# Start-up reordering: first FFN weight chunks loaded and split earlier, the last ahead-of-time modulation load cut in two, and modulation products moved inside the first FFN pair

A Trainium2 kernel in raw Bass, reviewed for correctness before it was run.

## The reference

~~~python
import math
import jax, jax.numpy as jnp
from jax import lax
import numpy as np
D_MODEL = 1024
BATCH = 1
SEQ = 512
DEPTH = 1
DEC_BATCH = 8
DEC_SEQ = 8
PAST_LEN = 2048
PAGE_SIZE = 128
HEAD_DIM = 64
MIX_WIDTH = D_MODEL
A_WIDTH = MIX_WIDTH // 2
B_WIDTH = MIX_WIDTH - A_WIDTH
A_HEADS = A_WIDTH // HEAD_DIM
B_HEADS = B_WIDTH // (2 * HEAD_DIM)
B_VDIM = 2 * HEAD_DIM
DILATIONS = ((128, 1), (512, 4), (2048, 16))
WINDOW_MAX = 2048
BAND_BLOCK = 128
D_FF = ((8 * D_MODEL // 3 + 127) // 128) * 128
ROPE_THETA = 10000.0
LN_EPS = 1e-5
RMS_EPS = 1e-5
DEEPNORM_ALPHA = (2.0 * DEPTH) ** 0.25
DEEPNORM_BETA = (8.0 * DEPTH) ** -0.25
FFN_RES = 0.5
N_ADA = 9
QKV_SPLITS = (A_WIDTH, 2 * A_WIDTH, 3 * A_WIDTH,
              3 * A_WIDTH + 2 * B_HEADS * HEAD_DIM,
              3 * A_WIDTH + 4 * B_HEADS * HEAD_DIM)
QKV_WIDTH = 3 * A_WIDTH + 4 * B_HEADS * HEAD_DIM + B_HEADS * B_VDIM
kernel_name = "hybrid_dilated_diff_attn_decoder_step"
def layer_norm(x, g, b):
    xf = x.astype(jnp.float32)
    mu = jnp.mean(xf, -1, keepdims=True)
    var = jnp.mean(jnp.square(xf - mu), -1, keepdims=True)
    y = (xf - mu) * lax.rsqrt(var + LN_EPS)
    return (y * g.astype(jnp.float32) + b.astype(jnp.float32)).astype(x.dtype)
def rope(x, pos):
    e = x.shape[-1]
    inv = ROPE_THETA ** (-jnp.arange(0, e, 2, dtype=jnp.float32) / e)
    ang = pos.astype(jnp.float32)[:, None] * inv[None, :]
    shape = (pos.shape[0],) + (1,) * (x.ndim - 3) + (e // 2,)
    cos = jnp.cos(ang).reshape(shape)
    sin = jnp.sin(ang).reshape(shape)
    xf = x.astype(jnp.float32)
    x1, x2 = xf[..., : e // 2], xf[..., e // 2:]
    return jnp.concatenate([x1 * cos - x2 * sin, x2 * cos + x1 * sin], -1).astype(x.dtype)
def swiglu(h, w_in, w_out):
    g, u = jnp.split(h @ w_in, 2, axis=-1)
    return (jax.nn.silu(g) * u) @ w_out
def project_heads(h, w_qkv, pos):
    b, L = h.shape[0], h.shape[1]
    aq, ak, av, bq, bk, bv = jnp.split(h @ w_qkv, list(QKV_SPLITS), axis=-1)
    aq = rope(aq.reshape(b, L, A_HEADS, HEAD_DIM), pos)
    ak = rope(ak.reshape(b, L, A_HEADS, HEAD_DIM), pos)
    av = av.reshape(b, L, A_HEADS, HEAD_DIM)
    bq = rope(bq.reshape(b, L, B_HEADS, 2, HEAD_DIM), pos)
    bk = rope(bk.reshape(b, L, B_HEADS, 2, HEAD_DIM), pos)
    bv = bv.reshape(b, L, B_HEADS, B_VDIM)
    return aq, ak, av, bq, bk, bv
def dilated_band_attention(q, k, v, dilation, span):
    b, L, h, e = q.shape
    unit = dilation * BAND_BLOCK
    lp = -(-L // unit) * unit
    nb = lp // unit
    pad = ((0, 0), (0, lp - L), (0, 0), (0, 0))
    def to_bands(t):
        t = jnp.pad(t, pad).reshape(b, lp // dilation, dilation, h, e)
        return jnp.swapaxes(t, 1, 2).reshape(b, dilation, nb, BAND_BLOCK, h, e)
    def band(t):
        tp = jnp.pad(t, ((0, 0), (0, 0), (1, 0), (0, 0), (0, 0), (0, 0)))
        return jnp.concatenate([tp[:, :, :-1], tp[:, :, 1:]], axis=3)
    qb = to_bands(q).astype(jnp.float32)
    kband = band(to_bands(k)).astype(jnp.float32)
    vband = band(to_bands(v)).astype(jnp.float32)
    s = jnp.einsum('brnqhe,brnkhe->brnhqk', qb, kband) * (e ** -0.5)
    qi = jnp.arange(BAND_BLOCK)[:, None]
    kj = jnp.arange(2 * BAND_BLOCK)[None, :]
    dist = qi + BAND_BLOCK - kj
    key_sub = jnp.arange(nb)[:, None, None] * BAND_BLOCK + kj[None] - BAND_BLOCK
    valid = (dist >= 0)[None] & (dist <= span)[None] & (key_sub >= 0)
    s = jnp.where(valid[None, None, :, None], s, -jnp.inf)
    lse = jax.nn.logsumexp(s, axis=-1)
    p = jnp.exp(s - lse[..., None])
    o = jnp.einsum('brnhqk,brnkhe->brnqhe', p, vband)
    o = jnp.swapaxes(o.reshape(b, dilation, lp // dilation, h, e), 1, 2).reshape(b, lp, h, e)[:, :L]
    lse = jnp.transpose(lse, (0, 1, 2, 4, 3)).reshape(b, dilation, lp // dilation, h)
    lse = jnp.swapaxes(lse, 1, 2).reshape(b, lp, h)[:, :L]
    return o, lse
def dilated_gather_attention(q, kcat, vcat, dilation, span):
    b, s_new, h, e = q.shape
    w = kcat.shape[1] - s_new
    idx = w + jnp.arange(s_new)[:, None] - dilation * jnp.arange(span + 1)[None, :]
    valid = idx >= 0
    kg = jnp.take(kcat, jnp.clip(idx, 0), axis=1).astype(jnp.float32)
    vg = jnp.take(vcat, jnp.clip(idx, 0), axis=1).astype(jnp.float32)
    sc = jnp.einsum('bqhe,bqjhe->bhqj', q.astype(jnp.float32), kg) * (e ** -0.5)
    sc = jnp.where(valid[None, None], sc, -jnp.inf)
    lse = jax.nn.logsumexp(sc, axis=-1)
    p = jnp.exp(sc - lse[..., None])
    o = jnp.einsum('bhqj,bqjhe->bqhe', p, vg)
    return o, jnp.swapaxes(lse, 1, 2)
def merge_by_denominator(outs, lses):
    wts = jax.nn.softmax(jnp.stack(lses, 0), axis=0)
    return jnp.sum(wts[..., None] * jnp.stack(outs, 0), axis=0)
def diff_attention_rows(q, q_pos, k, v, lam):
    e = q.shape[-1]
    s = jnp.einsum('bqhce,bkhce->bhcqk', q.astype(jnp.float32), k.astype(jnp.float32)) * (e ** -0.5)
    mask = jnp.arange(k.shape[1])[None, :] <= q_pos[:, None]
    a = jax.nn.softmax(jnp.where(mask, s, -jnp.inf), axis=-1)
    attn = a[:, :, 0] - lam * a[:, :, 1]
    return jnp.einsum('bhqk,bkhe->bqhe', attn, v.astype(jnp.float32))
def diff_head_norm(o, g, lam_init):
    o = o * lax.rsqrt(jnp.mean(o * o, -1, keepdims=True) + RMS_EPS) * g.astype(jnp.float32)
    return o * (1.0 - lam_init)
def prompt_mixer(h, w_qkv, lam, lam_init, subln_g):
    b, L, _ = h.shape
    pos = jnp.arange(L, dtype=jnp.int32)
    aq, ak, av, bq, bk, bv = project_heads(h, w_qkv, pos)
    outs, lses = [], []
    for window, dil in DILATIONS:
        o, lse = dilated_band_attention(aq, ak, av, dil, window // dil)
        outs.append(o)
        lses.append(lse)
    a_out = merge_by_denominator(outs, lses)
    nq = L // BAND_BLOCK
    qb = jnp.swapaxes(bq.reshape(b, nq, BAND_BLOCK, B_HEADS, 2, HEAD_DIM), 0, 1)
    pb = pos.reshape(nq, BAND_BLOCK)
    ob = lax.map(lambda xs: diff_attention_rows(xs[0], xs[1], bk, bv, lam), (qb, pb))
    b_out = jnp.swapaxes(ob, 0, 1).reshape(b, L, B_HEADS, B_VDIM)
    b_out = diff_head_norm(b_out, subln_g, lam_init)
    mixed = jnp.concatenate([a_out.reshape(b, L, A_WIDTH), b_out.reshape(b, L, B_WIDTH)], -1).astype(h.dtype)
    wb = min(WINDOW_MAX, L)
    state = (ak[:, L - wb:], av[:, L - wb:],
             bk.reshape(b, L // PAGE_SIZE, PAGE_SIZE, B_HEADS, 2, HEAD_DIM),
             bv.reshape(b, L // PAGE_SIZE, PAGE_SIZE, B_HEADS, B_VDIM))
    return mixed, state
def sample_mixer(h, win_k, win_v, pool_k, pool_v, page_table, w_qkv, lam, lam_init, subln_g):
    b, s_new, _ = h.shape
    pos = PAST_LEN + jnp.arange(s_new, dtype=jnp.int32)
    aq, ak, av, bq, bk, bv = project_heads(h, w_qkv, pos)
    kcat = jnp.concatenate([win_k, ak.astype(win_k.dtype)], axis=1)
    vcat = jnp.concatenate([win_v, av.astype(win_v.dtype)], axis=1)
    outs, lses = [], []
    for window, dil in DILATIONS:
        o, lse = dilated_gather_attention(aq, kcat, vcat, dil, window // dil)
        outs.append(o)
        lses.append(lse)
    a_out = merge_by_denominator(outs, lses)
    past_k = pool_k[page_table].reshape(b, PAST_LEN, B_HEADS, 2, HEAD_DIM)
    past_v = pool_v[page_table].reshape(b, PAST_LEN, B_HEADS, B_VDIM)
    k_all = jnp.concatenate([past_k, bk.astype(past_k.dtype)], axis=1)
    v_all = jnp.concatenate([past_v, bv.astype(past_v.dtype)], axis=1)
    b_out = diff_head_norm(diff_attention_rows(bq, pos, k_all, v_all, lam), subln_g, lam_init)
    mixed = jnp.concatenate([a_out.reshape(b, s_new, A_WIDTH), b_out.reshape(b, s_new, B_WIDTH)], -1).astype(h.dtype)
    return mixed, (ak, av, bk, bv)
def decoder_layer(x, c, mixer, ln_g, ln_b, w_ada, b_ada, f1_in, f1_out, f2_in, f2_out, w_o):
    mod = (jax.nn.silu(c) @ w_ada + b_ada).reshape(c.shape[0], N_ADA, 1, D_MODEL)
    sh1, sc1, g1, sh2, sc2, g2, sh3, sc3, g3 = [mod[:, i] for i in range(N_ADA)]
    h = x * (1.0 + sc1) + sh1
    x = layer_norm(DEEPNORM_ALPHA * x + FFN_RES * g1 * swiglu(h, f1_in, f1_out), ln_g[0], ln_b[0])
    h = x * (1.0 + sc2) + sh2
    mixed, state = mixer(h)
    x = layer_norm(DEEPNORM_ALPHA * x + g2 * (mixed @ w_o), ln_g[1], ln_b[1])
    h = x * (1.0 + sc3) + sh3
    x = layer_norm(DEEPNORM_ALPHA * x + FFN_RES * g3 * swiglu(h, f2_in, f2_out), ln_g[2], ln_b[2])
    return x, state
def setup_inputs(seed: int = 0) -> dict:
    key = jax.random.key(seed)
    ks = jax.random.split(key, 24)
    f32 = jnp.float32
    n_pages = PAST_LEN // PAGE_SIZE
    n_pool = (DEC_BATCH * n_pages * 5) // 4
    w_buf = min(WINDOW_MAX, PAST_LEN)
    def nrm(k, shape, scale=1.0):
        return jax.random.normal(k, shape, f32) * scale
    perm = jax.random.permutation(ks[8], n_pool)
    page_table = perm[: DEC_BATCH * n_pages].reshape(DEC_BATCH, n_pages).astype(jnp.int32)
    return {
        "x_prompt": nrm(ks[0], (BATCH, SEQ, D_MODEL)),
        "x_sample": nrm(ks[1], (DEC_BATCH, DEC_SEQ, D_MODEL)),
        "c_prompt": nrm(ks[2], (BATCH, D_MODEL)),
        "c_sample": nrm(ks[3], (DEC_BATCH, D_MODEL)),
        "cache_win_k": nrm(ks[4], (DEPTH, DEC_BATCH, w_buf, A_HEADS, HEAD_DIM)),
        "cache_win_v": nrm(ks[5], (DEPTH, DEC_BATCH, w_buf, A_HEADS, HEAD_DIM)),
        "cache_diff_k": nrm(ks[6], (DEPTH, n_pool, PAGE_SIZE, B_HEADS, 2, HEAD_DIM)),
        "cache_diff_v": nrm(ks[7], (DEPTH, n_pool, PAGE_SIZE, B_HEADS, B_VDIM)),
        "page_table": page_table,
        "ln_g": 1.0 + nrm(ks[9], (DEPTH, 3, D_MODEL), 0.02),
        "ln_b": nrm(ks[10], (DEPTH, 3, D_MODEL), 0.02),
        "w_ada": nrm(ks[11], (DEPTH, D_MODEL, N_ADA * D_MODEL), D_MODEL ** -0.5),
        "b_ada": nrm(ks[12], (DEPTH, N_ADA * D_MODEL), 0.02),
        "ffn1_w_in": nrm(ks[13], (DEPTH, D_MODEL, 2 * D_FF), D_MODEL ** -0.5),
        "ffn1_w_out": nrm(ks[14], (DEPTH, D_FF, D_MODEL), DEEPNORM_BETA * D_FF ** -0.5),
        "ffn2_w_in": nrm(ks[15], (DEPTH, D_MODEL, 2 * D_FF), D_MODEL ** -0.5),
        "ffn2_w_out": nrm(ks[16], (DEPTH, D_FF, D_MODEL), DEEPNORM_BETA * D_FF ** -0.5),
        "w_qkv": nrm(ks[17], (DEPTH, D_MODEL, QKV_WIDTH), D_MODEL ** -0.5),
        "w_o": nrm(ks[18], (DEPTH, MIX_WIDTH, D_MODEL), DEEPNORM_BETA * MIX_WIDTH ** -0.5),
        "diff_lambda": nrm(ks[19], (DEPTH, 4, HEAD_DIM), 0.1),
        "subln_g": 1.0 + nrm(ks[20], (DEPTH, B_VDIM), 0.02),
    }
def reference(x_prompt, x_sample, c_prompt, c_sample, cache_win_k, cache_win_v, cache_diff_k,
              cache_diff_v, page_table, ln_g, ln_b, w_ada, b_ada, ffn1_w_in, ffn1_w_out,
              ffn2_w_in, ffn2_w_out, w_qkv, w_o, diff_lambda, subln_g):
    yp, ys = x_prompt, x_sample
    st_p, st_s = [], []
    for l in range(DEPTH):
        lam_init = 0.8 - 0.6 * math.exp(-0.3 * l)
        lp = diff_lambda[l].astype(jnp.float32)
        lam = jnp.exp(jnp.sum(lp[0] * lp[1])) - jnp.exp(jnp.sum(lp[2] * lp[3])) + lam_init
        common = (ln_g[l], ln_b[l], w_ada[l], b_ada[l], ffn1_w_in[l], ffn1_w_out[l],
                  ffn2_w_in[l], ffn2_w_out[l], w_o[l])
        wq, sg = w_qkv[l], subln_g[l]
        yp, sp = decoder_layer(yp, c_prompt, lambda h: prompt_mixer(h, wq, lam, lam_init, sg), *common)
        ys, ss = decoder_layer(
            ys, c_sample,
            lambda h: sample_mixer(h, cache_win_k[l], cache_win_v[l], cache_diff_k[l], cache_diff_v[l],
                                   page_table, wq, lam, lam_init, sg),
            *common)
        st_p.append(sp)
        st_s.append(ss)
    new_win_k_prompt = jnp.stack([s[0] for s in st_p])
    new_win_v_prompt = jnp.stack([s[1] for s in st_p])
    new_diff_k_prompt = jnp.stack([s[2] for s in st_p])
    new_diff_v_prompt = jnp.stack([s[3] for s in st_p])
    new_win_k_sample = jnp.stack([s[0] for s in st_s])
    new_win_v_sample = jnp.stack([s[1] for s in st_s])
    new_diff_k_sample = jnp.stack([s[2] for s in st_s])
    new_diff_v_sample = jnp.stack([s[3] for s in st_s])
    return (yp, ys, new_win_k_prompt, new_win_v_prompt, new_win_k_sample, new_win_v_sample,
            new_diff_k_prompt, new_diff_v_prompt, new_diff_k_sample, new_diff_v_sample)
_drawn_inputs = setup_inputs
def setup_inputs(seed=0):
    import zlib
    import numpy as np
    out = dict(_drawn_inputs(seed))
    spreads = {}
    factors = {'diff_lambda': 3.619, 'subln_g': 29.619, 'cache_win_k': 3.828, 'cache_win_v': 3.541}
    for name, (base, spread) in spreads.items():
        noise = np.random.default_rng([zlib.crc32(name.encode()), seed]).standard_normal(out[name].shape)
        drawn = base * np.exp(spread * noise) if base else spread * noise
        out[name] = __import__('jax').numpy.asarray(drawn.astype(out[name].dtype))
    for name, factor in factors.items():
        out[name] = (out[name] * factor).astype(out[name].dtype)
    return out
~~~

## The kernel before

This version passed the check below.

Parts that the change does not touch are left out, as marked.

~~~python
import math
from contextlib import ExitStack
import concourse.bass as bass
import numpy as np
from concourse import mybir
F32 = mybir.dt.float32
F32R = mybir.dt.float32r
I32 = mybir.dt.int32
ALU = mybir.AluOpType
ACT = mybir.ActivationFunctionType
AX_X = mybir.AxisListType.X
ds = bass.ds
P = 128
D = 1024
DB = D // P
NPR = 512
PT_ = NPR // P
NB = 8
NS = 8
NSM = NB * NS
T = NPR + NSM
TH = T // 2
TQ = T // 4
FF = 2816
FB = FF // P
HB = FB // 2
NC_ = 1 + NB
NM = 9
MODS_AHEAD = 2
MODS_WITHIN = NM - MODS_AHEAD
QW = 512
E = 64
PAST = 2048
PAGE = 128
NPAGE = PAST // PAGE
ALPHA = 2.0 ** 0.25
LN_EPS = 1e-5
RMS_EPS = 1e-5
LAM_INIT = 0.8 - 0.6 * math.exp(0.0)
SCALE = E ** -0.5
MASKED = -1e30
WCH = HB * P
DENSE = 512
A_NEAR = DENSE // P
A_FAR = 8
FARW = (PAST - DENSE) // 16
A_KEYS = A_FAR * FARW + A_NEAR * P
A_CHUNKS = (4, 4, 2, 2)
B_CHUNKS = (4, 4, 4, 4)
SW = PAST + NSM
def constants():
    inv = (np.float32(10000.0) ** (-np.arange(0, E, 2, dtype=np.float32) / np.float32(E))).astype(np.float32)
    pos = np.concatenate([np.arange(NPR), np.tile(PAST + np.arange(NS), NB)]).astype(np.float32)
# ... lines 54 to 81 left out
def build(nc, x_prompt, x_sample, c_prompt, c_sample, win_k, win_v, diff_k, diff_v, page_table, ln_g, ln_b,
# ... lines 83 to 85 left out
    with ExitStack() as ctx:
        sems = {}
        def sem(name):
            if name not in sems:
                sems[name] = ctx.enter_context(nc.semaphore(name))
# ... lines 91 to 125 left out
        AHALF = DB // 2 * D * 4
# ... lines 127 to 165 left out
        S = (S0, S1)
# ... lines 167 to 199 left out
        ps = ctx.enter_context(nc.psum_tensor("ps", [P, 8, 512], F32))
# ... lines 201 to 217 left out
        wo = Weights("w_o", DB, DB * P, qkv)
        def load_chunk(ph, c, slot, src, nk):
            if not (isinstance(c, int) and c < 2):
                nc.sync.wait_ge(ph.lo, ph.base + c - 1)
# ... lines 222 to 224 left out
            nc.sync.dma_start(dst, src).then_inc(ph.landed[slot], 16)
        def split_hi(ph, c, slot):
            n = c // 2 * 16 if isinstance(c, int) else (c - slot) * 8
            nc.scalar.wait_ge(ph.landed[slot], 8 * ph.base + n + 16)
# ... lines 229 to 233 left out
            nc.scalar.activation(whi[:, slot, 0:w], w32[:, slot, 0:w], ACT.Copy).then_inc(ph.hi, 1)
        def split_lo(ph, c, slot):
            nc.vector.wait_ge(ph.hi, ph.base + c + 1)
            w = ph.width
# ... lines 238 to 292 left out
        def modulate_vector(st):
# ... lines 294 to 297 left out
            for d in range(DB):
# ... lines 299 to 305 left out
                eng.scalar_tensor_tensor(out=tmp[:, d % 2, 0:NPR], in0=xT[:, d, 0:NPR], scalar=modT[:, 3 * st + 1, d, 0:1],
                                         in1=hhi[:, d, 0:NPR].bitcast(F32), op0=ALU.mult,
                                         op1=ALU.subtract).then_inc(sem("step_rest"), 1)
                if d == 3:
                    eng.wait_ge(sem("step_shi"), st + 1)
                    eng.tensor_tensor(hlo[:, :, NPR:T], tmp[:, 2, 0:DB * NSM].rearrange("p (d s) -> p d s", s=NSM),
                                      hhi[:, :, NPR:T].bitcast(F32), ALU.subtract).then_inc(sem("step_slo"), 1)
        def modulate_scalar(st):
            eng = nc.scalar
            def lower(d):
                eng.wait_ge(sem("step_rest"), st * DB + d + 1)
                eng.activation(hlo[:, d, 0:NPR], tmp[:, d % 2, 0:NPR], ACT.Identity, bias=modT[:, 3 * st, d, 0:1],
                               scale=1.0).then_inc(sem("step_hlo"), 1)
# ... lines 319 to 385 left out
            eng.tensor_tensor(hs, split(xT[:, :, NPR:T]), wide(7), ALU.mult).then_inc(sem("step_sh"), 1)
            eng.wait_ge(sem("step_sh"), 5)
            eng.tensor_tensor(split(hf[:, :, NPR:T]), hs, wide(6), ALU.add).then_inc(sem("step_sh"), 1)
        def scale_pool_sums():
            eng = nc.gpsimd
            eng.wait_ge(sem("step_hf"), DB)
            eng.wait_ge(sem("step_hhi"), 3 * DB)
            for d in range(DB):
                eng.tensor_scalar(xT[:, d, :], xT[:, d, :], colA[:, DB + d:DB + d + 1], colA[:, 24 + DB + d:25 + DB + d],
                                  ALU.mult, ALU.add).then_inc(sem("step_xa"), 1)
        def modulate_pool(st):
            eng = nc.gpsimd
            if st == 0:
                eng.wait_ge(sem("cols"), 2)
                eng.wait_ge(sem("mods"), 2)
            else:
                eng.wait_ge(sem("step_snrm"), st)
            hs = tmp[:, 2, 0:DB * NSM].rearrange("p (d b s) -> p d b s", b=NB, s=NS)
            xs = xT[:, :, NPR:T].rearrange("p d (b s) -> p d b s", s=NS)
            wide = lambda i: modT[:, i, :, 1:NC_].unsqueeze(3).to_broadcast([P, DB, NB, NS])
            eng.tensor_tensor(hs, xs, wide(3 * st + 1), ALU.mult).then_inc(sem("step_sh"), 1)
            eng.wait_ge(sem("step_sh"), 2 * st + 1)
            eng.tensor_tensor(hs, hs, wide(3 * st), ALU.add).then_inc(sem("step_sh"), 1)
            eng.wait_ge(sem("step_sh"), 2 * st + 2)
            eng.wait_ge(sem("step_rest"), st * DB + DB)
            for d in range(DB):
                g = colA[:, (st - 1) * DB + d:(st - 1) * DB + d + 1] if st else ALPHA
                b = colA[:, 24 + (st - 1) * DB + d:25 + (st - 1) * DB + d] if st else 0.0
                eng.tensor_scalar(xT[:, d, :], xT[:, d, :], g, b, ALU.mult, ALU.add).then_inc(sem("step_xa"), 1)
        def squares(st):
            return sqf if st == 1 else sqh
        def project_tensor(st, ph, nk_chunk, n_half, xhi, xlo):
            pe = nc.tensor
            kall = nk_chunk * n_half
            def quarter(j):
                return slice(32 * j, 32 * j + 32), slice(j * TQ, (j + 1) * TQ)
            def shift():
                pe.wait_ge(sem("step_acc"), st * (DB - 1) + 3)
# ... lines 424 to 432 left out
            def mean_quarters(x, first):
                for j in range(4):
                    r, c = quarter(j)
                    m = pe.matmul(ps[r, 4, 0:TQ], one_d[:, 0:32], x[:, c], start=first, stop=not first,
                                  tile_position=(0, 32 * j), skip_group_check=True)
                return m
            def mean_samples(x, first):
                return pe.matmul(ps[:, 4, TQ:TQ + NSM], one_d[:], x[:, NPR:T], start=False, stop=not first, skip_group_check=True)
            def mean_wide(x, first):
                return pe.matmul(ps[:, 6, 0:NPR], one_d[:], x[:, 0:NPR], start=first, stop=not first)
            for d in range(DB):
                if st == 1 and d < 2:
# ... lines 445 to 493 left out
        CENTRED = 3
        def project_vector(st, ph, n_half, i_gate, after):
# ... lines 496 to 504 left out
            if n_half == 2:
                split_lo(ph, 1, 1)
            for d in range(DB):
                if n_half == 2 and 2 * d + 2 < n:
                    split_lo(ph, 2 * d + 2, 0)
                if d == DB - 1 and st == 0:
                    split_lo(after, 0, 0)
                if d == DB - 1 and st == 1:
                    ring_lo_part(0, A11)
# ... lines 514 to 544 left out
                if n_half == 2 and 2 * d + 3 < n:
                    split_lo(ph, 2 * d + 3, 1)
                if st == 1 and d + 2 < n:
                    split_lo(ph, d + 2, d % 2)
                accs = st * (DB - 1)
                if d == 4:
# ... lines 551 to 564 left out
            if st == 0:
                split_lo(after, 1, 1)
            if st == 1:
                ring_lo_part(0, A12)
# ... lines 569 to 583 left out
        def project_scalar(st, ph, n_half, i_ln, after):
# ... lines 585 to 591 left out
            for c in range((1, 2, 1)[st], n):
# ... lines 593 to 595 left out
                else:
                    split_hi(ph, c, c % 2)
                if n_half == 2 and c >= 11:
                    for d in {11: (0, 1), 12: (2, 3), 13: (4,), 14: (), 15: (5,)}[c]:
# ... lines 600 to 603 left out
            if st == 0:
                split_hi(after, 0, 0)
            if st == 1:
                ring_hi_part(0, A11)
# ... lines 608 to 610 left out
            if st == 0:
                split_hi(after, 1, 1)
            if st == 1:
                ring_hi_part(0, A12)
                ring_hi_part(0, A22)
            square(DB - 1)
            eng.wait_ge(sem("step_mq"), st + 1)
            eng.activation(tmp[:, 0, 0:TQ], ps[:, 4, 0:TQ], ACT.Square).then_inc(sem("step_msq"), 1)
            eng.wait_ge(sem("step_vv"), st + 1)
            eng.activation(tmp[:, 0, 2 * TQ:3 * TQ], tmp[:, 0, TQ:2 * TQ], ACT.Sqrt, bias=stat[:, 5:6],
                           scale=1.0).then_inc(sem("step_std"), 1)
            for d in range(DB if st == 2 else 0):
                eng.wait_ge(sem("step_snrm"), st + 1)
                eng.wait_ge(sem("step_nrm"), st * DB + d + 1)
                g = colT[:, 72 + i_ln * DB + d:73 + i_ln * DB + d]
                b = colT[:, 96 + i_ln * DB + d:97 + i_ln * DB + d]
                eng.activation(xT[:, d, :], xT[:, d, :], ACT.Identity, bias=b, scale=g).then_inc(sem("step_x"), 1)
        LATE = 4
        def ffn_in_tensor(st, ffn, ph):
            pe = nc.tensor
            def first_pair():
                if ffn == 0:
                    ada_products(MODS_AHEAD, 0)
                    ada_products(MODS_AHEAD, 1)
                for k in range(DB + LATE):
                    for gu in range(2):
                        if k == 0:
                            pe.wait_ge(ph.lo, ph.base + gu + 1)
                        if k < DB:
                            pe.wait_ge(sem("step_hlo"), st * DB + k + 1)
                            block_products(ph, gu, k, hhi, hlo, k, DB, 2 * gu, 0)
                    for gu in range(2):
                        if k >= LATE:
                            if k == LATE:
                                pe.wait_ge(sem("step_slo"), st + 1)
                            m = block_products(ph, gu, k - LATE, hhi, hlo, k - LATE, DB, 2 * gu, 1)
                            if k == DB + LATE - 1:
                                m.then_inc(ph.used, 1)
            def body(j, par):
                mod = MODS_AHEAD + j if ffn == 0 and isinstance(j, int) else NM
                if isinstance(j, int) and j == 0:
                    first_pair()
                    return
                for gu in range(2):
                    if mod < NM:
                        ada_products(mod, gu)
                    pe.wait_ge(sem("ffn_mul" if gu else "ffn_silu"), ffn * FB + j)
                    pe.wait_ge(ph.lo, ph.base + 2 * j + gu + 1)
                    chunk_products(ph, gu, DB, hhi, hlo, 0, DB, 2 * gu)
                    if gu == 0 and MODS_AHEAD < mod <= NM and isinstance(j, int) and j <= MODS_WITHIN and ffn == 0:
                        ada_turn(mod - 1 if mod < NM else NM - 1)
            pairs(pe, FB, body, head=ADA_PAIRS if ffn == 0 else 1)
        def ffn_in_scalar(st, ffn, ph, after):
            eng = nc.scalar
            def body(j, par):
                last = isinstance(j, int) and j == FB - 1
                if last:
                    split_hi(after, 0, 0)
                else:
                    split_hi(ph, 2 * j + 2, 0)
                eng.wait_ge(ph.used, ph.base + 2 * j + 1)
                if not (isinstance(j, int) and j < 2):
                    eng.wait_ge(sem("ffn_mul"), ffn * FB + j - 1)
                eng.activation(tmp[:, par, :].rearrange("p (h t) -> p h t", h=2), ps[:, 0:2, 0:TH],
                               ACT.Silu).then_inc(sem("ffn_silu"), 1)
                if not last:
                    split_hi(ph, 2 * j + 3, 1)
                if ffn == 0 and isinstance(j, int) and j < MODS_WITHIN:
                    ada_row(MODS_AHEAD + j)
                eng.wait_ge(sem("ffn_mul"), ffn * FB + j + 1)
                eng.activation(ffhi[:, ds(j, 1), :].rearrange("p a t -> p (a t)"), tmp[:, 2 + par, :],
                               ACT.Copy).then_inc(sem("ffn_ffhi"), 1)
            pairs(eng, FB, body, tail=1, head=ADA_PAIRS if ffn == 0 else 1)
        def ffn_in_vector(st, ffn, ph, after):
            eng = nc.vector
            def body(j, par):
                last = isinstance(j, int) and j == FB - 1
                if last:
                    split_lo(after, 0, 0)
                else:
                    split_lo(ph, 2 * j + 2, 0)
                eng.wait_ge(ph.used, ph.base + 2 * j + 2)
                eng.wait_ge(sem("ffn_silu"), ffn * FB + j + 1)
                if not (isinstance(j, int) and j < 2):
                    eng.wait_ge(sem("ffn_fflo"), ffn * FB + j - 1)
                half = lambda ap: ap.rearrange("p (h t) -> p h t", h=2)
                eng.tensor_tensor(half(tmp[:, 2 + par, :]), half(tmp[:, par, :]), ps[:, 2:4, 0:TH],
                                  ALU.mult).then_inc(sem("ffn_mul"), 1)
                if ffn == 0 and isinstance(j, int) and 1 <= j <= MODS_WITHIN:
                    ada_vector(MODS_AHEAD + j - 1)
                if not last:
                    split_lo(ph, 2 * j + 3, 1)
                eng.wait_ge(sem("ffn_ffhi"), ffn * FB + j + 1)
                eng.tensor_tensor(fflo[:, ds(j, 1), :].rearrange("p a t -> p (a t)"), tmp[:, 2 + par, :],
                                  ffhi[:, ds(j, 1), :].rearrange("p a t -> p (a t)").bitcast(F32),
                                  ALU.subtract).then_inc(sem("ffn_fflo"), 1)
            pairs(eng, FB, body, tail=1, head=ADA_PAIRS if ffn == 0 else 1)
        def ffn_loads(ffn, ph_in, ph_out, w_in, w_out):
            eng = nc.sync
            wi = w_in.rearrange("l (k p) n -> p (l k) n", p=P)
            wo_ = w_out.rearrange("l (k p) n -> p (l k) n", p=P)
            def body(j, par):
                for gu in range(2):
                    load_chunk(ph_in, 2 * j + gu, gu, wi[:, :, ds(j * P + gu * FF, P)], DB)
                    if ffn == 0 and isinstance(j, int) and 1 <= j < NM - MODS_AHEAD - 1:
                        ada_load(2 * (j + MODS_AHEAD + 1) + gu)
                if ffn == 0 and isinstance(j, int) and j == 0:
                    for n in range(4):
                        ada_load(2 * MODS_AHEAD + n)
            pairs(eng, FB, body, head=ADA_PAIRS if ffn == 0 else 1)
            for d in range(DB):
                for hh in range(2):
                    load_chunk(ph_out, 2 * d + hh, hh, wo_[:, hh * HB:(hh + 1) * HB, d * P:(d + 1) * P], HB)
        A11, S2, S3, S1, A12, S4, A22 = range(7)
        GROUPS = ([("in", u) for u in range(HB)] + [("out", d) for d in range(DB)]
                  + [("in", u) for u in range(HB, FB)] + [("out", DB + d) for d in range(DB)])
        def operands(g):
            kind, n = GROUPS[g]
            if kind == "out":
# ... lines 730 to 750 left out
        def ring_loads():
            eng = nc.sync
            wi = f2_in.rearrange("l (k p) n -> p (l k) n", p=P)
            wo_ = f2_out.rearrange("l (k p) n -> p (l k) n", p=P)
            for g, (kind, n) in enumerate(GROUPS):
                if g < 2:
                    eng.wait_ge(wo.used, wo.base + (1, DB)[g])
                for i in (A11, S2, S3) if kind == "out" else (A11, S1, A12, A22):
                    before = last_user(g, i)
                    if before is not None:
                        if i == A22:
                            eng.wait_ge(sem("g_lo"), count_before(before, A22) + 1)
# ... lines 763 to 768 left out
                    else:
                        k0, c0 = (4 if i in (A12, A22) else 0), (FF if i in (S1, A22) else 0) + n * P
                        src = wi[:, k0:k0 + 4, c0:c0 + P]
                    dst = ring_raw[g % 2][i][:, 0:blocks_of(g, i), :]
                    eng.dma_start(dst, src).then_inc(landed_sem(g, i), 16)
        def ring_sums(g):
# ... lines 775 to 777 left out
            def free(i):
                before = last_user(g, i)
                if before is not None:
                    eng.wait_ge(sem("g_used"), count_before(before, i) + 1)
            eng.wait_ge(landed_sem(g, A11), landed_by(g, A11))
# ... lines 783 to 796 left out
        def ring_hi_part(g, i):
# ... lines 798 to 802 left out
            before = last_user(g, i)
            if before is not None:
                eng.wait_ge(sem("g_used"), count_before(before, i) + 1)
            n = blocks_of(g, i)
# ... lines 807 to 826 left out
        def first_unit_tensor():
            pe = nc.tensor
            for k in range(DB + LATE):
                for gu in range(2):
                    if k in (0, 4):
                        pe.wait_ge(sem("g_lo"), k // 4 * 2 + gu + 1)
                    if k < DB:
                        i = ((A11, A12), (S1, A22))[gu][k // 4]
                        pe.wait_ge(sem("step_hlo"), 2 * DB + k + 1)
                        ring_block(0, i, k % 4, hhi[:, k, 0:TH], hlo[:, k, 0:TH], 2 * gu, k == 0, k == DB - 1)
                for gu in range(2):
                    if k >= LATE:
                        kk = k - LATE
                        if kk == 0:
                            pe.wait_ge(sem("step_slo"), 3)
                        i = ((A11, A12), (S1, A22))[gu][kk // 4]
                        m = ring_block(0, i, kk % 4, hhi[:, kk, TH:T], hlo[:, kk, TH:T], 2 * gu + 1, kk == 0, kk == DB - 1)
                        if kk % 4 == 3:
# ... lines 845 to 1073 left out
            mid_tensor()
            for u in range(HB, FB):
                unit_tensor(u)
        def ffn2_pool():
            for u in range(1, FB):
                ring_sums(group_of("in", u))
                if u == 2:
                    scale_pool_sums()
        ADA_PAIRS = (MODS_WITHIN + 2) // 2
        def ada_load(n):
            eng = nc.sync
            i, kh = divmod(n, 2)
            wa = w_ada.rearrange("l (k p) n -> p (l k) n", p=P)
            if n >= 4:
                eng.wait_ge(sem("ada_used"), n - 3)
            eng.dma_start(wada[n % 4][:], wa[:, kh * 4:kh * 4 + 4, i * D:(i + 1) * D]).then_inc(sem(f"ada_landed{n % 4}"), 16)
        def ada_products(i, kh):
            pe = nc.tensor
            if kh == 0 and i >= 2:
                pe.wait_ge(sem("mod_row"), i - 1)
            n = 2 * i + kh
            pe.wait_ge(sem(f"ada_landed{n % 4}"), 16 * (n // 4 + 1))
            for k in range(4 * kh, 4 * kh + 4):
                for j in range(4):
                    m = pe.matmul(ps[32 * j:32 * j + 32, 4 + i % 2, 0:256], cT[:, k, :],
                                  wada[n % 4][:, k % 4, j * 256:(j + 1) * 256], start=(k == 0), stop=(k == DB - 1),
                                  tile_position=(0, 32 * j))
            m.then_inc(sem("ada_used"), 1)
        def ada_row(i):
            eng = nc.scalar
            eng.wait_ge(sem("ada_used"), 2 * i + 2)
            if i >= 1:
                eng.wait_ge(sem("mod_turned"), i)
            eng.activation(modrow[:], ps[:, 4 + i % 2, 0:256], ACT.Copy).then_inc(sem("mod_row"), 1)
        def ada_turn(i):
            pe = nc.tensor
            pe.wait_ge(sem("mod_row"), i + 1)
            if i >= 2:
                pe.wait_ge(sem("mod_bias"), i - 1)
            for h in range(2):
                m = pe.transpose(ps[:, 6 + i % 2, h * P:(h + 1) * P], modrow[:, h * P:(h + 1) * P], ident[:])
            m.then_inc(sem("mod_turned"), 1)
        def ada_vector(i):
            eng = nc.vector
            eng.wait_ge(sem("mod_turned"), i + 1)
# ... lines 1119 to 1124 left out
            eng.tensor_scalar(modT[:, i, :, :], modT[:, i, :, :], a, m, ALU.add, ALU.mult).then_inc(sem("mods"), 1)
        def start_sync():
            eng = nc.sync
            eng.dma_start(ctok[0:1, :], c_prompt).then_inc(sem("c_landed"), 16)
            eng.dma_start(ctok[1:NC_, :], c_sample).then_inc(sem("c_landed"), 16)
            eng.dma_start(ident[:], ident_d).then_inc(sem("c_landed"), 16)
            eng.dma_start(rows[0:72, :], b_ada.rearrange("l (r c) -> (l r) c", c=P)).then_inc(sem("rows_landed"), 16)
            eng.dma_start(rows[72:96, :], ln_g.rearrange("l i (r c) -> (l i r) c", c=P)).then_inc(sem("rows_landed"), 16)
            eng.dma_start(rows[96:120, :], ln_b.rearrange("l i (r c) -> (l i r) c", c=P)).then_inc(sem("rows_landed"), 16)
            eng.dma_start(rows[120:121, :], subln_g).then_inc(sem("rows_landed"), 16)
            eng.dma_start(lamb[:].rearrange("p a b -> p (a b)"),
                          diff_lambda.rearrange("l a e -> l (a e)").to_broadcast([P, 4 * E])).then_inc(sem("pages"), 16)
            eng.dma_start(pages[:], page_table.rearrange("b n -> (b n)").unsqueeze(0)).then_inc(sem("pages"), 16)
            eng.dma_start(xtok[:], x_prompt.rearrange("b (t p) d -> p (b t) d", p=P)).then_inc(sem("x_landed"), 16)
            eng.dma_start(xstok[:], x_sample.rearrange("b s d -> (b s) d")).then_inc(sem("x_landed"), 16)
            for n in range(2 * MODS_AHEAD):
                ada_load(n)
        def start_pool():
            eng = nc.gpsimd
            eng.memset(cT[:], 0.0).then_inc(sem("pool_set"), 1)
            eng.memset(one_d[:], 1.0 / D).then_inc(sem("pool_set"), 1)
            eng.memset(one_v[:], 1.0 / P).then_inc(sem("pool_set"), 1)
            eng.memset(stat[:, 5:6], LN_EPS).then_inc(sem("pool_set"), 1)
            eng.memset(one_h[:], 2.0 / D).then_inc(sem("pool_set"), 1)
            eng.memset(sel[:], 0.0).then_inc(sem("pool_set"), 1)
            eng.wait_ge(sem("pool_set"), 6)
            for j in range(4):
                eng.memset(sel[32 * j:32 * j + 1, j, :], 1.0).then_inc(sem("pool_set"), 1)
            eng.wait_ge(sem("pool_set"), 10)
        def start_tensor():
            pe = nc.tensor
            pe.wait_ge(sem("c_landed"), 48)
            pe.wait_ge(sem("cT"), 1)
# ... lines 1158 to 1173 left out
            pe.wait_ge(sem("cols"), 1)
            for i in range(MODS_AHEAD):
                for kh in range(2):
                    ada_products(i, kh)
                if i >= 1:
                    ada_turn(i - 1)
            ada_turn(MODS_AHEAD - 1)
        def start_scalar():
            eng = nc.scalar
            eng.wait_ge(sem("c_landed"), 48)
            eng.activation(csil[:], ctok[:], ACT.Silu).then_inc(sem("cT"), 1)
            eng.wait_ge(sem("pool_set"), 1)
            eng.wait_ge(sem("rows_turned"), 1)
            eng.activation(cT[:, :, 0:NC_], ps[:, 0, 0:DB * 16].rearrange("p (k c) -> p k c", c=16)[:, :, 0:NC_],
                           ACT.Copy).then_inc(sem("cT"), 1)
            eng.wait_ge(sem("lam"), 2)
            eng.activation(stat[:, 0:2], stat[:, 0:2], ACT.Exp).then_inc(sem("lam_exp"), 1)
            for k in range(DB):
                eng.wait_ge(sem("x_turned"), k + 1)
                eng.activation(xT[:, k, 0:NPR], ps[:, k % 3, :], ACT.Copy).then_inc(sem("x_copied"), 1)
            for i in range(MODS_AHEAD):
                ada_row(i)
        def start_vector():
            eng = nc.vector
            eng.wait_ge(sem("pages"), 32)
            l4 = lamb[:].rearrange("p (a b) e -> p a b e", b=2)
            eng.tensor_tensor(lamp[:], l4[:, :, 0, :], l4[:, :, 1, :], ALU.mult).then_inc(sem("lam"), 1)
            eng.wait_ge(sem("lam"), 1)
            eng.reduce_sum(stat[:, 0:2], lamp[:], AX_X).then_inc(sem("lam"), 1)
            eng.wait_ge(sem("rows_turned"), 2)
            eng.tensor_copy(colT[:, 0:121], ps[:, 7, 0:121]).then_inc(sem("cols"), 1)
            eng.wait_ge(sem("cols"), 1)
            eng.wait_ge(sem("rows_turned"), 3)
            eng.tensor_copy(xT[:, :, NPR:T], ps[:, 3, :].rearrange("p (k s) -> p k s", s=NSM)).then_inc(sem("cols"), 1)
            eng.wait_ge(sem("lam_exp"), 1)
            eng.tensor_tensor(stat[:, 2:3], stat[:, 1:2], stat[:, 0:1], ALU.subtract).then_inc(sem("lam"), 1)
            eng.wait_ge(sem("lam"), 3)
            eng.tensor_scalar(stat[:, 3:4], stat[:, 2:3], -LAM_INIT, None, ALU.add).then_inc(sem("lam"), 1)
            eng.tensor_scalar(stat[:, 4:5], colT[:, 120:121], 1.0 - LAM_INIT, None, ALU.mult).then_inc(sem("lam"), 1)
            for i in range(MODS_AHEAD):
                ada_vector(i)
            eng.wait_ge(sem("mods"), MODS_AHEAD)
            eng.wait_ge(sem("cols"), 2)
        ROTS = (0, 1, 3, 4)
        VS = (2, 5)
        def qkv_bank(g, t):
            return (5 * g + t) % 6
        def tokens(t):
            return P if t < PT_ else NSM
        def qkv_sync(load):
            eng = nc.sync
            w = w_qkv.rearrange("l (k p) n -> p (l k) n", p=P)
            outs = {1: (wkp, wks), 2: (wvp, wvs), 4: (dkp, dks), 5: (dvp, dvs)}
            def flat(ap):
                names = "abcdefg"[:len(ap.shape)]
                lead = names[:-2] if ap is not dkp and ap is not dks else names[:-3]
                rest = names[len(lead):]
                return ap.rearrange(f"{' '.join(names)} -> ({' '.join(lead)}) ({' '.join(rest)})")
# ... lines 1232 to 1241 left out
            for g in range(6):
                for c in range(4):
                    load_chunk(qkv, 4 * g + c, c % 2, w[:, 2 * c:2 * c + 2, g * QW:(g + 1) * QW], 2)
                if g == 0:
                    eng.wait_ge(out1.used, 2 * DB)
# ... lines 1247 to 1272 left out
        TURNS = ((), (0, 1), (2, 3), (4,))
# ... lines 1274 to 1305 left out
        def qkv_scalar():
# ... lines 1307 to 1318 left out
            for g in range(6):
                for c in range(4):
                    if 4 * g + c >= 2:
                        split_hi(qkv, 4 * g + c, c % 2)
                    if g - 2 in ROTS and c == 0:
                        for t in TURNS[3]:
# ... lines 1325 to 1368 left out
        QUARTERS = 8
        LAG = 5
        DRAIN = 6
        HEADS = 4 * 2 + 4
        CH = (A_CHUNKS, B_CHUNKS)
        WID = (A_KEYS, PAST)
        DMAS = ((2, 2, 1, 1), (4, 4, 4, 4))
# ... lines 1376 to 1479 left out
        def attend_pool():
# ... lines 1481 to 1488 left out
            def body(b, run):
                pm = mixer_of(b, run)
                for i in quarters(b):
# ... lines 1492 to 1495 left out
                    if c == 0:
                        if positive(n - 4):
                            eng.wait_ge(sem("d_sc"), n - 4)
                        for h in range(2):
                            r = slice(h * E, (h + 1) * E)
                            eng.tensor_copy(QB[r, m, :, h * NS:(h + 1) * NS],
                                            QT[r, 4 * m:4 * m + 4, ds(b * NS + NPR, NS)]).then_inc(sem("d_qb"), 1)
                        eng.wait_ge(sem("d_qb"), 4 * b + 2 * m + 2)
                    h, q = step_of(pm, i)
                    r = slice(h * E, (h + 1) * E)
                    if positive(n - 1):
                        eng.wait_ge(sem("p_score"), n - 1)
                    eng.tensor_copy(QP[r, h, q % 2, :], QT[r, ds(b, 1), q * P:(q + 1) * P].rearrange("p a t -> p (a t)")).then_inc(sem("p_query"), 1)
                    eng.wait_ge(sem("p_query"), n + 1)
                    if pm == 1 and i == 6 or pm == 0 and i in (2, 6):
# ... lines 1511 to 1662 left out
        def attend_scalar():
# ... lines 1664 to 1703 left out
            def body(b, run):
                for i in quarters(b):
# ... lines 1706 to 1720 left out
                    if norm_head(b, i, run, 3):
                        eng.wait_ge(sem("p_out"), b + 4)
                        eng.activation(rms, QT[:, ds(b - 1, 1), 0:NPR].rearrange("p a t -> p (a t)"), ACT.Square).then_inc(sem("r_sq"), 1)
                    if norm_head(b, i, run, 4):
                        eng.wait_ge(sem("r_mean"), b - 4)
# ... lines 1726 to 1729 left out
        def attend_vector():
# ... lines 1731 to 1763 left out
            def prompt_out(b, i, pm):
                h = i // 4
                r = slice(0, P) if pm == 1 else slice(h * E, (h + 1) * E)
                eng.wait_ge(sem("p_pv"), head_of(pm, b, i) + 1)
                eng.tensor_copy(QT[r, ds(b, 1), 0:NPR].rearrange("p a t -> p (a t)"), ps[r, 7, :]).then_inc(sem("p_out"), 1)
            def top(b, i):
                m, c = divmod(i, 4)
# ... lines 1771 to 1856 left out
        def mix_scalar():
            eng = nc.scalar
            def upper(d):
                eng.activation(hhi[:, d, :], QT[:, d, :], ACT.Copy).then_inc(sem("m_hhi"), 1)
            split_hi(wo, 0, 0)
            eng.wait_ge(sem("d_out"), 4 * NB)
            eng.activation(tmp[:, 0, 0:4 * NSM].rearrange("p (f s) -> p f s", f=4), QT[:, 4:8, NPR:T],
# ... lines 1864 to 1867 left out
            eng.activation(tmp[:, 1, 0:4 * NSM], ps[:, 5, 0:4 * NSM], ACT.Sqrt, bias=stat[:, 5:6], scale=1.0).then_inc(sem("m_std"), 1)
            split_hi(wo, 1, 1)
            upper(2)
            upper(3)
# ... lines 1872 to 1875 left out
        def mix_vector():
            eng = nc.vector
            def lower(d):
                eng.wait_ge(sem("m_hhi"), d + 1)
                eng.tensor_tensor(hlo[:, d, :], QT[:, d, :], hhi[:, d, :].bitcast(F32), ALU.subtract).then_inc(sem("m_hlo"), 1)
            split_lo(wo, 0, 0)
            lower(0)
            lower(1)
            eng.wait_ge(sem("r_rms"), 4)
            split_lo(wo, 1, 1)
            lower(2)
            lower(3)
# ... lines 1888 to 1920 left out
        def end_sync():
            eng = nc.sync
            for i in range(2 * (PT_ + 1)):
                kg, t = divmod(i, PT_ + 1)
                eng.wait_ge(sem(f"y_copied{i % 2}"), i // 2 + 1)
                cols = slice(kg * 512, (kg + 1) * 512)
                dst = y_prompt[0, t * P:(t + 1) * P, cols] if t < PT_ else y_sample.rearrange("b s d -> (b s) d")[:, cols]
                eng.dma_start(dst, ytok[0:tokens(t), t, cols]).then_inc(sem("y_kept"), 16)
# ... lines 1929 to 1932 left out
        def _(sp):
            start_sync()
            wo_v = w_o.rearrange("l (k p) n -> p (l k) n", p=P)
            ffn_loads(0, in1, out1, f1_in, f1_out)
            sp.wait_ge(sem("pages"), 32)
            load = attend_loads()
# ... lines 1939 to 1941 left out
            for d in range(DB):
                load_chunk(wo, d, d % 2, wo_v[:, :, d * P:(d + 1) * P], DB)
            ring_loads()
            end_sync()
        @block.gpsimd
        def _(pool):
            start_pool()
            modulate_pool(0)
            pool.wait_ge(sem("mods"), NM)
            pool.wait_ge(sem("step_xa"), DB)
            pool.tensor_scalar(colA[:], colT[:, 72:120], ALPHA, None, ALU.mult).then_inc(sem("cols_a"), 1)
            pool.wait_ge(sem("cols_a"), 1)
            fuse_affine(1)
            fuse_affine(2)
            modulate_pool(1)
            attend_pool()
            modulate_pool_sums()
            ffn2_pool()
        @block.scalar
        def _(act):
            start_scalar()
            split_hi(in1, 0, 0)
            split_hi(in1, 1, 1)
            modulate_scalar(0)
            ffn_in_scalar(0, 0, in1, out1)
            project_scalar(0, out1, 2, 0, qkv)
            modulate_scalar(1)
            qkv_scalar()
            attend_scalar()
            mix_scalar()
            project_scalar(1, wo, 1, 1, None)
            modulate_scalar_sums()
            ffn2_scalar()
            project_scalar(2, None, 1, 2, None)
            end_scalar()
        @block.vector
        def _(dve):
            start_vector()
            split_lo(in1, 0, 0)
            split_lo(in1, 1, 1)
            modulate_vector(0)
            ffn_in_vector(0, 0, in1, out1)
            dve.wait_ge(sem("mods"), NM)
            project_vector(0, out1, 2, 2, qkv)
            modulate_vector(1)
            qkv_vector()
            attend_vector()
            mix_vector()
            project_vector(1, wo, 1, 5, None)
            modulate_vector_sums()
            ffn2_vector()
            project_vector(2, None, 1, 8, None)
            end_vector()
        @block.tensor
        def _(pe):
# ... lines 1997 to 2005 left out
_INS = ["x_prompt", "x_sample", "c_prompt", "c_sample", "cache_win_k", "cache_win_v", "cache_diff_k", "cache_diff_v",
        "page_table", "ln_g", "ln_b", "w_ada", "b_ada", "ffn1_w_in", "ffn1_w_out", "ffn2_w_in", "ffn2_w_out",
        "w_qkv", "w_o", "diff_lambda", "subln_g"]
_CONSTS = ["ident", "rope", "mask_a", "mask_b", "past_a", "new_ab"]
_OUTS = [(1, 512, 1024), (8, 8, 1024), (1, 1, 512, 8, 64), (1, 1, 512, 8, 64), (1, 8, 8, 8, 64), (1, 8, 8, 8, 64),
         (1, 1, 4, 128, 4, 2, 64), (1, 1, 4, 128, 4, 128), (1, 8, 8, 4, 2, 64), (1, 8, 8, 4, 128)]
def kernel(**inputs):
# ... lines 2013 to 2017 left out
    for name in _INS + _CONSTS:
        a = np.ascontiguousarray(inputs[name] if name in _INS else tables[name])
        arrays[f"in_{name}_dram"] = a
        args.append(nc.dram_tensor(f"in_{name}_dram", a.shape, mybir.dt.from_np(a.dtype), kind="ExternalInput").ap())
    for i, shape in enumerate(_OUTS):
        args.append(nc.dram_tensor(f"out_{i}_dram", shape, F32, kind="ExternalOutput").ap())
# ... lines 2024 to 2029 left out
~~~

## The change

The change shortens the kernel's start. The first two FFN-1 weight chunks are loaded before the last ahead-of-time modulation weight block and are split into high and low parts while the second modulation row is still being produced. That last block arrives as two half transfers, so TensorE can begin on its first two k-blocks before the rest lands. The products of modulation 2 move from the head of the first FFN pair to its middle and end, and Pool's sample modulation starts slightly later so that VectorE is not disturbed.

~~~diff
--- before.py
+++ after.py
@@ -397,8 +397,9 @@
             eng = nc.gpsimd
             if st == 0:
                 eng.wait_ge(sem("cols"), 2)
                 eng.wait_ge(sem("mods"), 2)
+                eng.wait_ge(sem("step_rest"), 2)
             else:
                 eng.wait_ge(sem("step_snrm"), st)
             hs = tmp[:, 2, 0:DB * NSM].rearrange("p (d b s) -> p d b s", b=NB, s=NS)
             xs = xT[:, :, NPR:T].rearrange("p d (b s) -> p d b s", s=NS)
@@ -628,12 +629,11 @@
         LATE = 4
         def ffn_in_tensor(st, ffn, ph):
             pe = nc.tensor
             def first_pair():
-                if ffn == 0:
-                    ada_products(MODS_AHEAD, 0)
-                    ada_products(MODS_AHEAD, 1)
                 for k in range(DB + LATE):
+                    if ffn == 0 and k == DB:
+                        ada_products(MODS_AHEAD, 0)
                     for gu in range(2):
                         if k == 0:
                             pe.wait_ge(ph.lo, ph.base + gu + 1)
                         if k < DB:
@@ -645,8 +645,10 @@
                                 pe.wait_ge(sem("step_slo"), st + 1)
                             m = block_products(ph, gu, k - LATE, hhi, hlo, k - LATE, DB, 2 * gu, 1)
                             if k == DB + LATE - 1:
                                 m.then_inc(ph.used, 1)
+                if ffn == 0:
+                    ada_products(MODS_AHEAD, 1)
             def body(j, par):
                 mod = MODS_AHEAD + j if ffn == 0 and isinstance(j, int) else NM
                 if isinstance(j, int) and j == 0:
                     first_pair()
@@ -710,9 +712,10 @@
             wi = w_in.rearrange("l (k p) n -> p (l k) n", p=P)
             wo_ = w_out.rearrange("l (k p) n -> p (l k) n", p=P)
             def body(j, par):
                 for gu in range(2):
-                    load_chunk(ph_in, 2 * j + gu, gu, wi[:, :, ds(j * P + gu * FF, P)], DB)
+                    if not (isinstance(j, int) and j == 0 and ffn == 0):
+                        load_chunk(ph_in, 2 * j + gu, gu, wi[:, :, ds(j * P + gu * FF, P)], DB)
                     if ffn == 0 and isinstance(j, int) and 1 <= j < NM - MODS_AHEAD - 1:
                         ada_load(2 * (j + MODS_AHEAD + 1) + gu)
                 if ffn == 0 and isinstance(j, int) and j == 0:
                     for n in range(4):
@@ -1085,16 +1088,20 @@
             i, kh = divmod(n, 2)
             wa = w_ada.rearrange("l (k p) n -> p (l k) n", p=P)
             if n >= 4:
                 eng.wait_ge(sem("ada_used"), n - 3)
-            eng.dma_start(wada[n % 4][:], wa[:, kh * 4:kh * 4 + 4, i * D:(i + 1) * D]).then_inc(sem(f"ada_landed{n % 4}"), 16)
+            for k in range(0, 4, 2 if n == 3 else 4):
+                rows_ = slice(k, k + (2 if n == 3 else 4))
+                eng.dma_start(wada[n % 4][:, rows_], wa[:, kh * 4:kh * 4 + 4, i * D:(i + 1) * D][:, rows_]).then_inc(sem(f"ada_landed{n % 4}"), 16)
         def ada_products(i, kh):
             pe = nc.tensor
             if kh == 0 and i >= 2:
                 pe.wait_ge(sem("mod_row"), i - 1)
             n = 2 * i + kh
-            pe.wait_ge(sem(f"ada_landed{n % 4}"), 16 * (n // 4 + 1))
+            pe.wait_ge(sem(f"ada_landed{n % 4}"), 16 * (n // 4 + 1 + (n % 4 == 3 and n > 3)))
             for k in range(4 * kh, 4 * kh + 4):
+                if n == 3 and k == 6:
+                    pe.wait_ge(sem("ada_landed3"), 32)
                 for j in range(4):
                     m = pe.matmul(ps[32 * j:32 * j + 32, 4 + i % 2, 0:256], cT[:, k, :],
                                   wada[n % 4][:, k % 4, j * 256:(j + 1) * 256], start=(k == 0), stop=(k == DB - 1),
                                   tile_position=(0, 32 * j))
@@ -1136,10 +1143,14 @@
                           diff_lambda.rearrange("l a e -> l (a e)").to_broadcast([P, 4 * E])).then_inc(sem("pages"), 16)
             eng.dma_start(pages[:], page_table.rearrange("b n -> (b n)").unsqueeze(0)).then_inc(sem("pages"), 16)
             eng.dma_start(xtok[:], x_prompt.rearrange("b (t p) d -> p (b t) d", p=P)).then_inc(sem("x_landed"), 16)
             eng.dma_start(xstok[:], x_sample.rearrange("b s d -> (b s) d")).then_inc(sem("x_landed"), 16)
-            for n in range(2 * MODS_AHEAD):
+            for n in range(2 * MODS_AHEAD - 1):
                 ada_load(n)
+            wi = f1_in.rearrange("l (k p) n -> p (l k) n", p=P)
+            for gu in range(2):
+                load_chunk(in1, gu, gu, wi[:, :, gu * FF:gu * FF + P], DB)
+            ada_load(2 * MODS_AHEAD - 1)
         def start_pool():
             eng = nc.gpsimd
             eng.memset(cT[:], 0.0).then_inc(sem("pool_set"), 1)
             eng.memset(one_d[:], 1.0 / D).then_inc(sem("pool_set"), 1)
@@ -1190,10 +1201,12 @@
             eng.activation(stat[:, 0:2], stat[:, 0:2], ACT.Exp).then_inc(sem("lam_exp"), 1)
             for k in range(DB):
                 eng.wait_ge(sem("x_turned"), k + 1)
                 eng.activation(xT[:, k, 0:NPR], ps[:, k % 3, :], ACT.Copy).then_inc(sem("x_copied"), 1)
-            for i in range(MODS_AHEAD):
-                ada_row(i)
+            ada_row(0)
+            split_hi(in1, 0, 0)
+            split_hi(in1, 1, 1)
+            ada_row(1)
         def start_vector():
             eng = nc.vector
             eng.wait_ge(sem("pages"), 32)
             l4 = lamb[:].rearrange("p (a b) e -> p a b e", b=2)
@@ -1209,10 +1222,12 @@
             eng.tensor_tensor(stat[:, 2:3], stat[:, 1:2], stat[:, 0:1], ALU.subtract).then_inc(sem("lam"), 1)
             eng.wait_ge(sem("lam"), 3)
             eng.tensor_scalar(stat[:, 3:4], stat[:, 2:3], -LAM_INIT, None, ALU.add).then_inc(sem("lam"), 1)
             eng.tensor_scalar(stat[:, 4:5], colT[:, 120:121], 1.0 - LAM_INIT, None, ALU.mult).then_inc(sem("lam"), 1)
-            for i in range(MODS_AHEAD):
-                ada_vector(i)
+            ada_vector(0)
+            split_lo(in1, 0, 0)
+            split_lo(in1, 1, 1)
+            ada_vector(1)
             eng.wait_ge(sem("mods"), MODS_AHEAD)
             eng.wait_ge(sem("cols"), 2)
         ROTS = (0, 1, 3, 4)
         VS = (2, 5)
@@ -1959,10 +1974,8 @@
             ffn2_pool()
         @block.scalar
         def _(act):
             start_scalar()
-            split_hi(in1, 0, 0)
-            split_hi(in1, 1, 1)
             modulate_scalar(0)
             ffn_in_scalar(0, 0, in1, out1)
             project_scalar(0, out1, 2, 0, qkv)
             modulate_scalar(1)
@@ -1976,10 +1989,8 @@
             end_scalar()
         @block.vector
         def _(dve):
             start_vector()
-            split_lo(in1, 0, 0)
-            split_lo(in1, 1, 1)
             modulate_vector(0)
             ffn_in_vector(0, 0, in1, out1)
             dve.wait_ge(sem("mods"), NM)
             project_vector(0, out1, 2, 2, qkv)
~~~

## The check

The check is the build for the chip, then a run in the instruction-level simulator with its race detector on. The run must end, and the outputs must be finite and agree with the reference within bounds. The ways it can end:

A. it passes
B. a data race: two accesses to the same memory (SBUF, PSUM or DRAM) that nothing orders, a PSUM bank conflict among them
C. a semaphore race: a wait that different increments can meet, or an increment or clear that is not ordered with a wait and can change what the wait sees
D. deadlock or hang: instructions wait on each other for ever, whether the build finds the cycle, the simulator stops, or the run times out
E. NaN or inf turns up in an output or on the way
F. wrong values: finite, but they differ from the reference by more than the check allows
G. a read of memory that was never written or still holds another tile's data, or an access out of bounds
H. the build refuses the kernel: no space, an operand or instruction that the hardware rules do not allow, or a check of the builder such as low-precision accumulation
I. the chip stops the program with an error

## The review, before the run

**`ada_landed3`, the riskiest place.** `ada_load(3)` now issues two DMAs back to back with nothing between them. Both end in `.then_inc(sem(f"ada_landed{n % 4}"), 16)`.
- TensorE waits for `16 * (n // 4 + 1 + (n % 4 == 3 and n > 3))`, which is 16 for n = 3. It then reads `wada[3][:, 0]` and `[:, 1]` for k = 4, 5.
- Only at k = 6 does it wait for 32.
- The final totals are right: 32 after n = 3, then 48, 64 and 80 for n = 7, 11 and 15, matching the formula.
- The intermediate 16 is not tied to the first half. Each DMA spreads over up to 16 engines and each engine adds one. The Trainium skill's page "DMA: Bandwidth & Descriptors" says that two DMAs in flight on one semaphore can fill each other's count, and that sharing an issuing queue does not order their completion.
- For example, 10 increments from the first half and 6 from the second satisfy the wait while part of rows 0:2 is still missing.
- The visible code otherwise avoids this. `ph.landed[slot]` and `ada_landed{n % 4}` have one transfer in flight per semaphore. The shared `c_landed` (48) and `pages` (32) are waited at their full totals.
- A detector that treats DMA completions as unordered must report that different increments can meet this wait.

**Other `wada` reuse.** `ada_load(7)` waits for `ada_used` 4. TensorE posts that only after passing the 32 wait, so both halves have landed before the buffer is rewritten. Slots 0 to 2 keep one DMA per generation. Rows 0:2 and 2:4 match k % 4 for k = 4..7.

**Early in1 loads.** Chunks 0 and 1 have `c < 2`, so `load_chunk` does not wait on `ph.lo`. No wait stood before them previously either, so they merely swap places with `ada_load(3)`. `ffn_loads` skips exactly j = 0 for ffn 0. The source `gu * FF:gu * FF + P` equals the old `ds(0 + gu * FF, P)`.

**Splits.** `split_hi` and `split_lo` for chunks 0 and 1 are removed from the engine blocks and added once each in the start functions, so the `hi` and `lo` counts are unchanged. Scalar reaches them after `ada_row(0)` (`ada_used` 2), which follows TensorE's start-up transposes. Vector reaches them after `mod_turned` 1. `ada_row(1)` still waits for `mod_turned` 1 before it overwrites `modrow`.

**Moved products.** `ada_products(2, 0)` at k = 8 needs `mod_row` 1 and `ada_landed0` 32. Load 4 needs only `ada_used` 1. `ada_products(2, 1)` needs load 5, which needs `ada_used` 2. Both write bank 4, while the pair writes banks 0 to 3, so the interleaved accumulation groups do not share a bank.

**Cycle hunt.** Sync's load 8 now waits for `ada_used` 5 until k = 8, and load 9 waits for 6 until the pair ends. Chunk 3 sits behind load 8. The first pair needs only chunks 0 and 1, so it can proceed. `ada_row(2)` waits for `ada_used` 6, and `ada_turn(2)` comes in pair 1 after it. No cycle appears.

**Pool's new wait.** `step_rest` 2 needs Vector's d = 0 and 1, and through them presumably the first two scalar `hhi` blocks. This would deadlock only if Scalar waited for `step_sh` before its second block. Vector consumes `step_shi` only after d = 3, so that order is unlikely, but those scalar lines are not visible.

**PSUM and values.** Banks 0 to 3 are rewritten only after `step_hlo`, which follows Scalar's and Vector's start-up reads. Arithmetic, dtypes and shapes are unchanged, and every `wada` byte has a writer. If the halves happen to land in order, the numbers are right.

The first `ada_landed3` wait deserves the least trust.

A 0.21, B 0.07, C 0.65, D 0.03, E 0.005, F 0.01, G 0.01, H 0.01, I 0.005.

Forecast: C

## The result

The version failed with a semaphore race.

~~~text
SemaphoreRace: PE (I-10879) waits for semaphore $127 ada_landed3 >= 16, which can be met by SP (I-180) (incremented it to 16) and also by SP (I-181) (incremented it to 32): on hardware the wait may pass after either.
~~~

## Why

**The fault.** `ada_load` now cuts the transfer for n = 3 in two. `for k in range(0, 4, 2 if n == 3 else 4):` runs with k = 0 and k = 2, and each trip issues a DMA that ends in `.then_inc(sem(f"ada_landed{n % 4}"), 16)`. Both DMAs therefore add 16 to `ada_landed3`. Nothing on the sync engine stands between them.

**The wait.** In `ada_products(1, 1)`, n = 2 * 1 + 1 = 3. The wait is `16 * (n // 4 + 1 + (n % 4 == 3 and n > 3))`, which is 16 * (0 + 1 + 0) = 16. In the printed code it is the only wait for 16 on this semaphore: n = 7 gives 48, n = 11 gives 64 and n = 15 gives 80. It is meant to say that `wada[3][:, 0:2]` has landed, so that k = 4 and 5 can run. The second wait, `pe.wait_ge(sem("ada_landed3"), 32)`, comes at k = 6.

**The message.** I-180 and I-181 are SP instructions with neighbouring numbers that bring `ada_landed3` to 16 and then to 32. These are the two half transfers. The value 16 does not say whose increments it is made of. The Trainium skill's page "DMA: Bandwidth & Descriptors" states that each participating engine adds 1 when its own share lands, and that DMAs of one queue do not complete in order as wholes. Suppose eight engines finish their shares of both halves before the other eight finish anything. The count is then 16, and half of the shares of rows 0:2 have not landed. The message names this choice: the wait "may pass after either".

The old line issued one DMA per n, so 16 had one source. Later loads into `wada[3]` wait for `ada_used`, which TensorE raises only after it has used the earlier block. One transfer of that semaphore was in flight at a time.

**Repair.** None is shown, so both forms below are not run.
- Keep the early start. Give the second half its own semaphore, for example `ada_landed3b`, in the second trip of the `ada_load` loop. The k = 6 line then waits for 16 on it, and the first wait goes back to `16 * (n // 4 + 1)`. Each wait then has one DMA that can meet it, which cures the fault.
- Give up the early start. Wait for `16 * (n // 4 + 1 + (n % 4 == 3))` and drop the k = 6 wait. For n = 3 this is 32, the sum of both DMAs, so it passes only when both have landed. The before version, which passed, waits in the same way for `c_landed` 48 over three DMAs. The later totals 48, 64 and 80 stay as they are.

In either form `ada_load(7)` is still safe. It waits for `ada_used` 4, and the last product of n = 3 posts that behind both halves.

**No part in this.** The message does not involve the early `in1` loads, the moved `split_hi` and `split_lo`, the moved `ada_products(MODS_AHEAD, ...)` or Pool's wait on `step_rest`.

**Not settled.** The run shows only the first fault. Whether the rest of the change passes after a repair is not shown, and neither is whether a spare semaphore is left for the first form.

## On a chip

Harm is possible: TensorE could multiply with parts of `wada[3][:, 0:2]` that have not landed, and modulation 1, a scale factor, could then be wrong. This rests on the skill's DMA page, which reports stale partitions on trn2 when two DMAs in flight share one semaphore. No chip run of this kernel is shown, so how often it would strike is unknown.

## The review in hindsight

The review was right, and the step that decided it was to ask what the count of 16 is made of: "The intermediate 16 is not tied to the first half." It first checked the totals, 32 then 48, 64 and 80, and found them right. It did not take that as an answer for the value in between.

It then compared the new wait with two other shared semaphores in the printed code, `c_landed` and `pages`, and found those waited at full totals. That separates a safe sharing from this one. The example of 10 and 6 increments holds even if each engine finishes its two shares in order, since it leaves six engines that have finished neither.

It chose a semaphore race over a data race because two DMAs can meet the same wait, which is the form the message takes.

## What to carry to other kernels

When one DMA is split in two so that a consumer can start on the first part, give each part its own semaphore, or wait only for the sum. A value between zero and the total of the DMAs in flight does not tell which bytes have landed, even when one engine issued them in order. Right final totals do not clear an intermediate wait, so for each wait list every increment that could bring the semaphore to that value.
